# Second layer's adaLN modulation tiles moved earlier: tile places, load order, reduction points and waits

A Trainium2 kernel in raw Bass, reviewed for correctness before it was run.

## The reference

~~~python
import jax, jax.numpy as jnp
from jax import lax
import numpy as np
D_MODEL = 1024
BATCH = 1
SEQ = 256
DEPTH = 2
HEAD_DIM = 64
RMS_EPS = 1e-6
Q_BLOCK = 128
SPARSE_Q_BLOCK = 64
MLA_HEADS = 8
MLA_NOPE = 64
MLA_ROPE = 32
MLA_QK = MLA_NOPE + MLA_ROPE
MLA_V = 64
MLA_Q_RANK = 768
MLA_KV_RANK = 256
ROPE_THETA = 10000.0
MOBA_HEADS = 4
MOBA_BLOCK = 256
MOBA_TOPK = 3
DSA_HEADS = 4
IDX_HEADS = 16
IDX_DIM = 32
DSA_TOPK = 256
D_FF = -(-8 * D_MODEL // (3 * 256)) * 256
IN_WIDTHS = (MLA_Q_RANK, MLA_KV_RANK, MLA_ROPE,
             3 * MOBA_HEADS * HEAD_DIM, 3 * DSA_HEADS * HEAD_DIM,
             IDX_HEADS * IDX_DIM, IDX_DIM, IDX_HEADS, 3 * D_MODEL)
N_IN = sum(IN_WIDTHS)
kernel_name = "hybrid_mla_moba_dsa_gated_block"
def rms_norm(x, g, eps=RMS_EPS):
    xf = x.astype(jnp.float32)
    y = xf * lax.rsqrt(jnp.mean(xf * xf, axis=-1, keepdims=True) + eps)
    return (y * g.astype(jnp.float32)).astype(x.dtype)
def alibi_slopes(n):
    return jnp.asarray([2.0 ** (-8.0 * (i + 1) / n) for i in range(n)], dtype=jnp.float32)
def apply_rope(x, pos):
    half = x.shape[-1] // 2
    freqs = ROPE_THETA ** (-jnp.arange(half, dtype=jnp.float32) / half)
    ang = pos.astype(jnp.float32)[:, None] * freqs[None, :]
    cos, sin = jnp.cos(ang), jnp.sin(ang)
    x1 = x[..., :half].astype(jnp.float32)
    x2 = x[..., half:].astype(jnp.float32)
    return jnp.concatenate([x1 * cos - x2 * sin, x1 * sin + x2 * cos], -1).astype(x.dtype)
def split_columns(proj):
    outs, start = [], 0
    for wdt in IN_WIDTHS:
        outs.append(proj[..., start:start + wdt])
        start += wdt
    return outs
def dense_causal_attention(q, k, v):
    B, H, S, Dqk = q.shape
    scale = Dqk ** -0.5
    kpos = jnp.arange(S)
    def one(i):
        start = i * Q_BLOCK
        qi = lax.dynamic_slice_in_dim(q, start, Q_BLOCK, axis=2)
        qpos = start + jnp.arange(Q_BLOCK)
        s = jnp.einsum('bhqd,bhkd->bhqk', qi, k, preferred_element_type=jnp.float32) * scale
        s = jnp.where(kpos[None, :] <= qpos[:, None], s, -jnp.inf)
        p = jax.nn.softmax(s, axis=-1).astype(v.dtype)
        return jnp.einsum('bhqk,bhkd->bhqd', p, v)
    out = lax.map(one, jnp.arange(S // Q_BLOCK))
    return out.transpose(1, 2, 0, 3, 4).reshape(B, H, S, v.shape[-1])
def moba_attention(q, k, v, slopes):
    B, H, S, Dh = q.shape
    nb = -(-S // MOBA_BLOCK)
    pad = nb * MOBA_BLOCK - S
    k_pad = jnp.pad(k, ((0, 0), (0, 0), (0, pad), (0, 0)))
    v_pad = jnp.pad(v, ((0, 0), (0, 0), (0, pad), (0, 0)))
    kb = k_pad.reshape(B, H, nb, MOBA_BLOCK, Dh)
    vb = v_pad.reshape(B, H, nb, MOBA_BLOCK, Dh)
    k_mean = jnp.mean(kb.astype(jnp.float32), axis=3)
    n_sel = max(1, min(MOBA_TOPK, nb - 1))
    scale = Dh ** -0.5
    slope = slopes[None, :, None, None]
    bi = jnp.arange(B)[:, None, None, None]
    hi = jnp.arange(H)[None, :, None, None]
    blk_off = jnp.arange(MOBA_BLOCK)
    n_keys_sel = n_sel * MOBA_BLOCK
    def one(i):
        start = i * SPARSE_Q_BLOCK
        qi = lax.dynamic_slice_in_dim(q, start, SPARSE_Q_BLOCK, axis=2)
        qpos = start + jnp.arange(SPARSE_Q_BLOCK)
        own = start // MOBA_BLOCK
        k_own = lax.dynamic_slice_in_dim(k_pad, own * MOBA_BLOCK, MOBA_BLOCK, axis=2)
        v_own = lax.dynamic_slice_in_dim(v_pad, own * MOBA_BLOCK, MOBA_BLOCK, axis=2)
        kpos_own = own * MOBA_BLOCK + blk_off
        s_own = (jnp.einsum('bhqd,bhkd->bhqk', qi, k_own, preferred_element_type=jnp.float32) * scale
                 - slope * (qpos[:, None] - kpos_own[None, :]).astype(jnp.float32))
        s_own = jnp.where(kpos_own[None, :] <= qpos[:, None], s_own, -jnp.inf)
        gate = jnp.einsum('bhqd,bhnd->bhqn', qi.astype(jnp.float32), k_mean)
        gate = jnp.where(jnp.arange(nb) < own, gate, -jnp.inf)
        _, idx = lax.top_k(gate, n_sel)
        valid = jnp.repeat(idx < own, MOBA_BLOCK, axis=-1)
        k_sel = kb[bi, hi, idx].reshape(B, H, SPARSE_Q_BLOCK, n_keys_sel, Dh)
        v_sel = vb[bi, hi, idx].reshape(B, H, SPARSE_Q_BLOCK, n_keys_sel, Dh)
        kpos_sel = (idx[..., None] * MOBA_BLOCK + blk_off).reshape(B, H, SPARSE_Q_BLOCK, n_keys_sel)
        s_sel = (jnp.einsum('bhqd,bhqkd->bhqk', qi, k_sel, preferred_element_type=jnp.float32) * scale
                 - slope * (qpos[:, None] - kpos_sel).astype(jnp.float32))
        s_sel = jnp.where(valid, s_sel, -jnp.inf)
        p = jax.nn.softmax(jnp.concatenate([s_sel, s_own], axis=-1), axis=-1).astype(v.dtype)
        return (jnp.einsum('bhqk,bhqkd->bhqd', p[..., :n_keys_sel], v_sel)
                + jnp.einsum('bhqk,bhkd->bhqd', p[..., n_keys_sel:], v_own))
    out = lax.map(one, jnp.arange(S // SPARSE_Q_BLOCK))
    return out.transpose(1, 2, 0, 3, 4).reshape(B, H, S, Dh)
def dsa_attention(q, k, v, iq, ik, iw, slopes):
    B, H, S, Dh = q.shape
    n_keep = min(DSA_TOPK, S // 4)
    scale = Dh ** -0.5
    idx_scale = (IDX_DIM * IDX_HEADS) ** -0.5
    slope = slopes[None, :, None, None]
    kpos = jnp.arange(S)
    bi = jnp.arange(B)[:, None, None]
    def one(i):
        start = i * SPARSE_Q_BLOCK
        qpos = start + jnp.arange(SPARSE_Q_BLOCK)
        qi = lax.dynamic_slice_in_dim(q, start, SPARSE_Q_BLOCK, axis=2)
        iqi = lax.dynamic_slice_in_dim(iq, start, SPARSE_Q_BLOCK, axis=1)
        iwi = lax.dynamic_slice_in_dim(iw, start, SPARSE_Q_BLOCK, axis=1)
        dots = jnp.einsum('bqhd,bsd->bqhs', iqi, ik, preferred_element_type=jnp.float32)
        score = jnp.einsum('bqhs,bqh->bqs', jax.nn.relu(dots), iwi.astype(jnp.float32)) * idx_scale
        score = jnp.where(kpos[None, None, :] <= qpos[None, :, None], score, -jnp.inf)
        _, idx = lax.top_k(score, n_keep)
        valid = idx <= qpos[None, :, None]
        k_sel = k[bi, idx]
        v_sel = v[bi, idx]
        s = (jnp.einsum('bhqd,bqkhd->bhqk', qi, k_sel, preferred_element_type=jnp.float32) * scale
             - slope * (qpos[None, None, :, None] - idx[:, None]).astype(jnp.float32))
        s = jnp.where(valid[:, None], s, -jnp.inf)
        p = jax.nn.softmax(s, axis=-1).astype(v.dtype)
        return jnp.einsum('bhqk,bqkhd->bhqd', p, v_sel)
    out = lax.map(one, jnp.arange(S // SPARSE_Q_BLOCK))
    return out.transpose(1, 2, 0, 3, 4).reshape(B, H, S, Dh)
def token_mixer(h, w_in, g_cq, w_uq, g_ckv, w_ukv, qn_mla, kn_mla, qn_moba, kn_moba,
                qn_dsa, kn_dsa, w_br_a, w_br_b, w_br_c, w_out):
    B, S, _ = h.shape
    pos = jnp.arange(S)
    slopes = alibi_slopes(MOBA_HEADS + DSA_HEADS)
    proj = jnp.einsum('bsd,dn->bsn', h, w_in)
    cq, ckv, kr, qkv_b, qkv_c, iq, ik, iw, gate_logits = split_columns(proj)
    q_a = jnp.einsum('bsr,rn->bsn', rms_norm(cq, g_cq), w_uq).reshape(B, S, MLA_HEADS, MLA_QK)
    kv_a = jnp.einsum('bsr,rn->bsn', rms_norm(ckv, g_ckv), w_ukv).reshape(B, S, MLA_HEADS, MLA_NOPE + MLA_V)
    k_a = jnp.concatenate(
        [kv_a[..., :MLA_NOPE], jnp.broadcast_to(kr[:, :, None, :], (B, S, MLA_HEADS, MLA_ROPE))], axis=-1)
    v_a = kv_a[..., MLA_NOPE:].transpose(0, 2, 1, 3)
    q_a = rms_norm(q_a, qn_mla).transpose(0, 2, 1, 3)
    k_a = rms_norm(k_a, kn_mla).transpose(0, 2, 1, 3)
    q_a = jnp.concatenate([q_a[..., :MLA_NOPE], apply_rope(q_a[..., MLA_NOPE:], pos)], axis=-1)
    k_a = jnp.concatenate([k_a[..., :MLA_NOPE], apply_rope(k_a[..., MLA_NOPE:], pos)], axis=-1)
    y_a = dense_causal_attention(q_a, k_a, v_a).transpose(0, 2, 1, 3).reshape(B, S, MLA_HEADS * MLA_V)
    y_a = jnp.einsum('bsk,kd->bsd', y_a, w_br_a)
    qkv_b = qkv_b.reshape(B, S, 3, MOBA_HEADS, HEAD_DIM)
    q_b = rms_norm(qkv_b[:, :, 0], qn_moba).transpose(0, 2, 1, 3)
    k_b = rms_norm(qkv_b[:, :, 1], kn_moba).transpose(0, 2, 1, 3)
    v_b = qkv_b[:, :, 2].transpose(0, 2, 1, 3)
    y_b = moba_attention(q_b, k_b, v_b, slopes[0::2]).transpose(0, 2, 1, 3).reshape(B, S, MOBA_HEADS * HEAD_DIM)
    y_b = jnp.einsum('bsk,kd->bsd', y_b, w_br_b)
    qkv_c = qkv_c.reshape(B, S, 3, DSA_HEADS, HEAD_DIM)
    q_c = rms_norm(qkv_c[:, :, 0], qn_dsa).transpose(0, 2, 1, 3)
    k_c = rms_norm(qkv_c[:, :, 1], kn_dsa)
    v_c = qkv_c[:, :, 2]
    y_c = dsa_attention(q_c, k_c, v_c, iq.reshape(B, S, IDX_HEADS, IDX_DIM), ik, iw, slopes[1::2])
    y_c = jnp.einsum('bsk,kd->bsd', y_c.transpose(0, 2, 1, 3).reshape(B, S, DSA_HEADS * HEAD_DIM), w_br_c)
    g_a, g_b, g_c = jnp.split(jax.nn.sigmoid(gate_logits), 3, axis=-1)
    merged = g_a * y_a + g_b * y_b + g_c * y_c
    return jnp.einsum('bsd,de->bse', merged, w_out)
def swiglu(h, w_gu, w_down):
    gu = jnp.einsum('bsd,df->bsf', h, w_gu)
    g, u = jnp.split(gu, 2, axis=-1)
    return jnp.einsum('bsf,fd->bsd', jax.nn.silu(g) * u, w_down)
def setup_inputs(seed: int = 0) -> dict:
    key = jax.random.key(seed)
    ks = iter(jax.random.split(key, 32))
    L, D = DEPTH, D_MODEL
    def w(shape, fan_in):
        return jax.random.normal(next(ks), shape, jnp.float32) * fan_in ** -0.5
    def gain(n):
        return 1.0 + 0.02 * jax.random.normal(next(ks), (L, n), jnp.float32)
    return {
        "x": jax.random.normal(next(ks), (BATCH, SEQ, D), jnp.float32),
        "c": jax.random.normal(next(ks), (BATCH, D), jnp.float32),
        "w_ada": w((L, D, 6 * D), D),
        "b_ada": 0.02 * jax.random.normal(next(ks), (L, 6 * D), jnp.float32),
        "norm1": gain(D),
        "w_in": w((L, D, N_IN), D),
        "g_cq": gain(MLA_Q_RANK),
        "w_uq": w((L, MLA_Q_RANK, MLA_HEADS * MLA_QK), MLA_Q_RANK),
        "g_ckv": gain(MLA_KV_RANK),
        "w_ukv": w((L, MLA_KV_RANK, MLA_HEADS * (MLA_NOPE + MLA_V)), MLA_KV_RANK),
        "qn_mla": gain(MLA_QK),
        "kn_mla": gain(MLA_QK),
        "qn_moba": gain(HEAD_DIM),
        "kn_moba": gain(HEAD_DIM),
        "qn_dsa": gain(HEAD_DIM),
        "kn_dsa": gain(HEAD_DIM),
        "w_br_a": w((L, MLA_HEADS * MLA_V, D), MLA_HEADS * MLA_V),
        "w_br_b": w((L, MOBA_HEADS * HEAD_DIM, D), MOBA_HEADS * HEAD_DIM),
        "w_br_c": w((L, DSA_HEADS * HEAD_DIM, D), DSA_HEADS * HEAD_DIM),
        "w_out": w((L, D, D), D),
        "norm2": gain(D),
        "w_gu": w((L, D, 2 * D_FF), D),
        "w_down": w((L, D_FF, D), D_FF),
    }
def reference(x, c, w_ada, b_ada, norm1, w_in, g_cq, w_uq, g_ckv, w_ukv, qn_mla, kn_mla,
              qn_moba, kn_moba, qn_dsa, kn_dsa, w_br_a, w_br_b, w_br_c, w_out, norm2, w_gu, w_down):
    cond = jax.nn.silu(c)
    for l in range(DEPTH):
        mod = jnp.einsum('bd,dn->bn', cond, w_ada[l]) + b_ada[l]
        sh1, sc1, g1, sh2, sc2, g2 = [m[:, None, :] for m in jnp.split(mod, 6, axis=-1)]
        h = rms_norm(x, norm1[l]) * (1.0 + sc1) + sh1
        x = x + g1 * token_mixer(h, w_in[l], g_cq[l], w_uq[l], g_ckv[l], w_ukv[l], qn_mla[l], kn_mla[l],
                                 qn_moba[l], kn_moba[l], qn_dsa[l], kn_dsa[l],
                                 w_br_a[l], w_br_b[l], w_br_c[l], w_out[l])
        h = rms_norm(x, norm2[l]) * (1.0 + sc2) + sh2
        x = x + g2 * swiglu(h, w_gu[l], w_down[l])
    return x
_drawn_inputs = setup_inputs
def setup_inputs(seed=0):
    import zlib
    import numpy as np
    out = dict(_drawn_inputs(seed))
    spreads = {}
    factors = {'g_cq': 8.0,
     'g_ckv': 7.176,
     'qn_mla': 8.0,
     'kn_mla': 8.0,
     'qn_moba': 8.0,
     'kn_moba': 7.447,
     'qn_dsa': 8.0,
     'kn_dsa': 8.0}
    for name, (base, spread) in spreads.items():
        noise = np.random.default_rng([zlib.crc32(name.encode()), seed]).standard_normal(out[name].shape)
        drawn = base * np.exp(spread * noise) if base else spread * noise
        out[name] = __import__('jax').numpy.asarray(drawn.astype(out[name].dtype))
    for name, factor in factors.items():
        out[name] = (out[name] * factor).astype(out[name].dtype)
    return out
~~~

## The kernel before

This version passed the check below.

Parts that the change does not touch are left out, as marked.

~~~python
from contextlib import ExitStack
import numpy as np
import concourse.bass as bass
from concourse import mybir
F32 = mybir.dt.float32
F32R = mybir.dt.float32r
ALU = mybir.AluOpType
ACT = mybir.ActivationFunctionType
AX_X = mybir.AxisListType.X
P = 128
D = 1024
T = 256
DEPTH = 2
KT = D // P
TT = T // P
HD = 64
EPS = 1e-6
ROPE_THETA = 10000.0
A_HEADS, A_NOPE, A_ROPE, A_QK, A_V = 8, 64, 32, 96, 64
Q_RANK, KV_RANK = 768, 256
B_HEADS = C_HEADS = 4
IDX_HEADS, IDX_DIM = 16, 32
N_KEEP = min(256, T // 4)
D_FF = -(-8 * D // (3 * 256)) * 256
C_CKV = Q_RANK
C_KR = C_CKV + KV_RANK
C_B = C_KR + A_ROPE
C_C = C_B + 3 * B_HEADS * HD
C_IQ = C_C + 3 * C_HEADS * HD
C_IK = C_IQ + IDX_HEADS * IDX_DIM
C_IW = C_IK + IDX_DIM
C_G = C_IW + IDX_HEADS
C_BV = C_B + 2 * B_HEADS * HD
C_CV = C_C + 2 * C_HEADS * HD
RING = 3
SLAB = 2048
PA, PB = 2048, C_G - 2048
CB = PB // 3
FG = D_FF // 256
S_A = 0
S_B = S_A + KT
S_GATE0 = S_B + KT
S_UQ = S_GATE0 + 2
S_UKV = S_UQ + 3
S_GATE1 = S_UKV + 1
S_BR = S_GATE1 + 10
S_OUT = S_BR + 4
S_FF = S_OUT + 4
S_DOWN0 = S_FF + 4
S_PAIR = S_DOWN0 + 1
NS = S_PAIR + 3 * (FG - 2) + 1
NEG = -1.0e30
TAKEN = -3.0e38
IDX_SCALE = float((IDX_DIM * IDX_HEADS) ** -0.5)
SLOPES = [2.0 ** (-8.0 * (i + 1) / (B_HEADS + C_HEADS)) for i in range(B_HEADS + C_HEADS)]
R_N1, R_N2, R_GQ, R_GKV = 48, 56, 64, 70
ROWS = 72
SH1, SC1, G1, SH2, SC2, G2 = (KT * j for j in range(6))
ADA = [(SH1 + c, SC1 + c) for c in range(KT)] + [(G1 + c, G1 + c + 1) for c in range(0, KT, 2)] \
    + [(SH2 + c, SC2 + c) for c in range(KT)] + [(G2 + c, G2 + c + 1) for c in range(0, KT, 2)]
A_P, A_B, A_W, A_F = 0, 8, 12, 20
N_ADA = len(ADA)
ADA_SEQ = []
for _l in range(DEPTH):
    _tiles = [(_l, A_B + i) for i in range(12)]
    ADA_SEQ += [(*_tiles[i], i % 3) for i in range(6)] + [(*_tiles[i], i % 2) for i in range(6, 12)]
    _tiles = [(_l, A_F + i) for i in range(4)] + ([(_l + 1, A_P + i) for i in range(8)] if _l + 1 < DEPTH else [])
    ADA_SEQ += [(*t, i % 3) for i, t in enumerate(_tiles)]
K_ID = 0
K_CM = K_ID + P
K_ND = K_CM + P + T
K_COS = K_ND + P + T
K_SIN = K_COS + TT * A_ROPE
K_FAC = K_SIN + TT * A_ROPE
K_ALL = K_FAC + 2 * TT * 2 * B_HEADS
N_GAIN = 2 * A_QK + 4 * HD
def constants():
    t = np.zeros((P, K_ALL), np.float32)
    t[:, K_ID:K_ID + P] = np.eye(P)
    for tok in range(TT):
        q = tok * P + np.arange(P)[:, None]
        k = np.arange(P * (tok + 1))[None, :]
        at = tok * P
        t[:, K_CM + at:K_CM + at + k.size] = np.where(k <= q, 0.0, NEG)
        t[:, K_ND + at:K_ND + at + k.size] = np.where(k <= q, -(q - k), NEG)
        half = A_ROPE // 2
        freqs = np.float32(ROPE_THETA) ** (-np.arange(half, dtype=np.float32) / np.float32(half))
# ... lines 88 to 91 left out
        for kind in range(2):
            for h in range(B_HEADS):
                t[:, K_FAC + kind * 16 + tok * 8 + h] = HD ** -0.5 / SLOPES[2 * h + kind]
                t[:, K_FAC + kind * 16 + tok * 8 + 4 + h] = 1.0
# ... lines 96 to 108 left out
def slab_words(s):
    if S_B <= s < S_GATE0:
        return PB
    return 2 * Q_RANK if S_UQ <= s < S_UKV else SLAB
def gate_slab_no(g):
    return S_GATE0 + g if g < 2 else S_GATE1 + g - 2
def gate_bank(g):
    return 7 - g if g < 2 else g % 3 if g < 6 else g % 2
def gu_slab(i, kg):
    return S_PAIR + 3 * (i - 2) + kg
def down_slab(i):
    return S_DOWN0 if i == 0 else S_PAIR + 3 * (i - 1) + 2 if i < FG - 1 else NS - 1
HEADS = [("b", h) for h in range(B_HEADS)] + [("a", h) for h in range(A_HEADS)] + [("c", h) for h in range(C_HEADS)]
NH = len(HEADS)
def head_slope(kind, h):
    return 1.0 if kind == "a" else SLOPES[2 * h + (kind == "c")]
BR_BANKS = ((4, 6, 2), (0, 2, 4))
PAIR_Y = [4, 5, 0, 1, 2, 3, 6, 7]
GATE_STEPS = [1, 3, 5, 8, 10, 12, 15, 18]
GATE_AT = {GATE_STEPS[2 * i + 1]: 8 + i for i in range(4)}
NORM_BANKS = ((6, 7), (2, 3))
def build(nc, x, c, ada, slabs, vec, gain_rows, const, out):
    with ExitStack() as ctx:
        def sb(name, shape, dt=F32):
            return ctx.enter_context(nc.sbuf_tensor(name, shape, dt))
        def event(name, per_layer):
            return Event(ctx.enter_context(nc.semaphore(name)), per_layer)
# ... lines 136 to 209 left out
        bank = [ctx.enter_context(nc.psum_tensor(f"bank{i}", [P, 512], F32)) for i in range(8)]
# ... lines 211 to 274 left out
        mla_out_d = event("mla_out_d", 4)
        scored = event("scored", NH)
        maxed = event("maxed", NH)
        ttr_done = event("ttr_done", 2 * NH)
# ... lines 279 to 302 left out
        def _(sp):
# ... lines 304 to 327 left out
            for l in range(DEPTH):
                for s in range(KT if l == 0 else 0, NS):
                    if s == S_B:
                        if l:
                            sp.wait_ge(mqk_done.sem, mqk_done.at(l - 1, 2))
                        sp.dma_start(gains[:], gain_rows[l].partition_broadcast(P)).then_inc(gains_in.sem, 16)
                    load(l, s)
            for k in range(0, KT, 2):
                sp.wait_ge(x_done.sem, x_done.at(DEPTH - 1, 8 + k + 2))
                sp.dma_start(out[:, k * T:(k + 2) * T], x_t[:, k:k + 2, :].rearrange("p a t -> p (a t)"))\
                    .then_inc(out_stored.sem, 16)
            sp.wait_ge(out_stored.sem, 16 * KT // 2)
        @block.gpsimd
        def _(pool):
            nc.gpsimd.memset(eps, EPS).then_inc(zeros_ok.sem, 1)
            nc.gpsimd.memset(ones_row, 1.0).then_inc(ones_ok.sem, 1)
            nc.gpsimd.memset(ones[:], 1.0).then_inc(ones_ok.sem, 1)
            nc.gpsimd.memset(kz_t[:], 0.0).then_inc(zeros_ok.sem, 1)
            nc.gpsimd.memset(ikz[:], 0.0).then_inc(zeros_ok.sem, 1)
            def load_ada(n):
                l, tile, place = ADA_SEQ[n]
                before = [i for i in range(n) if ADA_SEQ[i][2] == place]
                pool.wait_ge(ada_used.sem, KT + (before[-1] + 1 if before else 0))
                pool.dma_start(ada_raw[place], ada[l, tile]).then_inc(ada_in[place].sem, 16)
            n = 0
            for l in range(DEPTH):
                for _ in range(10):
                    load_ada(n)
                    n += 1
                pool.wait_ge(scored.sem, scored.at(l, B_HEADS + A_HEADS))
                for _ in range(2):
                    load_ada(n)
                    n += 1
                pool.wait_ge(pv_done.sem, pv_done.at(l, NH))
                for _ in range(12 if l + 1 < DEPTH else 4):
                    load_ada(n)
                    n += 1
        @block.tensor
        def _(pe):
            pe.wait_ge(ones_ok.sem, 1)
            pe.wait_ge(cond_in.sem, 16)
            for m in range(2):
                last = nc.tensor.matmul(bank[m][:, :], ones_row, cond[0:1, 512 * m:512 * (m + 1)], start=True, stop=True)
            last.then_inc(cond_row.sem, 1)
            def busy(n):
                for _ in range(n):
                    nc.tensor.matmul(bank[2][:, 0:T], kz_t[:, 0, 0:P], kz_t[:, 0, :], start=True, stop=True)
            pe.wait_ge(zeros_ok.sem, 2)
            busy(5)
            pe.wait_ge(ones_ok.sem, 2)
            def slab(l, s):
                pe.wait_ge(lo_ready.sem, lo_ready.at(l, s + 1))
                return (l * NS + s) % RING
            def passes(b_out, st_hi, st_lo, mv_hi, mv_lo, start, stop):
# ... lines 382 to 384 left out
            def channel_tile(slot, o, col, offs, act_hi, act_lo, opens, first, final):
                for n, off in enumerate(offs):
                    last = passes(o, w_hi[:, slot, off + col:off + col + P], w_lo[:, slot, off + col:off + col + P],
                                  act_hi[n], act_lo[n], first and opens and n == 0, final and n == len(offs) - 1)
                return last
            def channel_slab(slot, tiles, first, final):
# ... lines 391 to 393 left out
            def norm_sum(l, which, p):
                if l == 0 and which == 0 and p < 2:
                    pe.wait_ge(sqv_done.sem, p + 1)
                else:
                    pe.wait_ge(sq_done.sem, sq_done.at(l, 4 * which + p - 1))
                b = bank[NORM_BANKS[which][0]]
                for kk in range(2):
                    for t in range(TT):
                        at = kk * T + t * P
                        last = nc.tensor.matmul(b[:, t:t + 1], norm_sq[p][:, at:at + P], ones[:, 0:1],
                                                start=(p == 0 and kk == 0 and t == 0), stop=(p == 3 and kk == 1),
                                                skip_group_check=True)
                if p == 3:
# ... lines 407 to 412 left out
            def gate_slab(l, g, tiles=(0, 1)):
                s = gate_slab_no(g)
                slot = slab(l, s)
                if g >= 5:
                    pe.wait_ge(gate_out.sem, gate_out.at(l, g - 2 if g < 8 else g - 1))
                hi, lo = [h_hi[:, k, :] for k in range(KT)], [h_lo[:, k, :] for k in range(KT)]
                last = channel_slab(slot, [(bank[gate_bank(g)][:, m * T:(m + 1) * T], m * P,
# ... lines 420 to 422 left out
            def token_slab(l, s, n_k, k0, width, n_chunk, cw, b0, first, final):
                slot = slab(l, s)
                for t in range(TT):
                    for ch in range(n_chunk):
                        for kk in range(n_k):
# ... lines 428 to 430 left out
                            o = bank[b0 + n_chunk * t + ch][:, 0:cw]
                            nc.tensor.matmul(o, a_hi, w_hi[:, slot, at:at + cw], start=(first and kk == 0), stop=False)
                            nc.tensor.matmul(o, a_lo, w_hi[:, slot, at:at + cw], start=False, stop=False)
                            last = nc.tensor.matmul(o, a_hi, w_lo[:, slot, at:at + cw], start=False,
                                                    stop=(final and kk == n_k - 1))
                last.then_inc(slab_used.sem, 1)
            for l in range(DEPTH):
# ... lines 438 to 557 left out
                def scores(n):
# ... lines 559 to 567 left out
                    nc.tensor.matmul(b[:, 0:P], q[:, 0:P], k[:, 0:P], start=True, stop=True)
                    nc.tensor.matmul(b[:, P:P + T], q[:, P:T], k[:, :], start=True, stop=True).then_inc(scored.sem, 1)
                def turn_p(n):
                    pe.wait_ge(p_ready.sem, p_ready.at(l, n + 1))
# ... lines 572 to 601 left out
                for hf in range(2):
# ... lines 603 to 608 left out
                    s = S_BR + 2 * hf
                    pe.wait_ge(y_lo_done.sem, y_lo_done.at(l, (B_HEADS + A_HEADS) // 2))
                    if hf:
                        pe.wait_ge(gate_out.sem, gate_out.at(l, 12))
# ... lines 613 to 700 left out
        def _(act):
# ... lines 702 to 728 left out
            def norm_scaled(l, which, k):
                act.wait_ge(xr_done.sem, xr_done.at(l, 4 * which + k // 2 + 1))
                if k >= 4:
                    act.wait_ge(hlo_done.sem, hlo_done.at(l, KT * which + k - 3))
                at = (SH2 if which else SH1) + k
                nc.scalar.activation(norm_h[k % 4], norm_x[k % 4], ACT.Identity, bias=mod[:, l, at:at + 1],
                                     scale=coef[:, l, 8 * which + k:8 * which + k + 1]).then_inc(hs_done.sem, 1)
# ... lines 736 to 752 left out
            def pass_a_out(l, n):
                if n < 7:
                    act.wait_ge(pa_done.sem, pa_done.at(l, n + 1))
                else:
                    act.wait_ge(slab_used.sem, slab_used.at(l, S_A + KT))
                at = PB + 512 * (n % 4)
                nc.scalar.activation(proj[:, n // 4, at:at + 512], bank[n][:, :], ACT.Copy).then_inc(chunk_out.sem, 1)
            def pass_b_out(l, n):
                if n < 5:
                    act.wait_ge(pb_done.sem, pb_done.at(l, n + 1))
                else:
                    act.wait_ge(slab_used.sem, slab_used.at(l, S_B + KT))
                at = CB * (n % 3)
                nc.scalar.activation(proj[:, n // 3, at:at + CB], bank[n][:, 0:CB], ACT.Copy).then_inc(chunk_out.sem, 1)
            for l in range(DEPTH):
                if l == 0:
# ... lines 769 to 778 left out
                    for k in range(KT):
# ... lines 780 to 782 left out
                        if k + 1 < KT:
                            hi(0, S_A + k + 1)
                else:
                    norm_std(l, 0)
                    norm_tiles(l, 0)
                    for k in range(2, KT):
                        hi(l, S_A + k)
                hi(l, S_B)
                hi(l, S_B + 1)
                for n in range(8):
                    pass_a_out(l, n)
                hi(l, S_B + 2)
                hi(l, S_B + 3)
                hi(l, S_B + 4)
                act.wait_ge(iq_tp.sem, iq_tp.at(l, 1))
                for j in range(2):
                    nc.scalar.activation(iq_t[:, 2 * j:2 * j + 2, :].rearrange("p a t -> p (a t)"), bank[6 + j][:, :],
                                         ACT.Copy).then_inc(iqt_done.sem, 1)
                hi(l, S_B + 5)
                hi(l, S_B + 6)
                hi(l, S_B + 7)
                hi(l, S_GATE0)
                hi(l, S_GATE0 + 1)
                for n in range(6):
                    pass_b_out(l, n)
                hi(l, S_UQ)
                act.wait_ge(chunk_out.sem, chunk_out.at(l, 14))
                act.wait_ge(ada_used.sem, KT + (24 if l else 0) + 6)
                for m, (c0, n) in enumerate(((0, Q_RANK), (Q_RANK, KV_RANK))):
                    for t in range(TT):
                        if m:
                            act.wait_ge(cq_ss.sem, cq_ss.at(l, t + 1))
                        nc.scalar.activation(acc[:, 1536 + Q_RANK * (t % 2):1536 + Q_RANK * (t % 2) + n],
                                             proj[:, t, c0:c0 + n], ACT.Square,
                                             accum_out=ssc[:, 2 * m + t:2 * m + t + 1]).then_inc(cq_ss.sem, 1)
                act.wait_ge(cq_tp.sem, cq_tp.at(l, 1))
                for k in range(KT):
                    nc.scalar.activation(y_hi[:, k, :], bank[k // 2][:, (k % 2) * T:(k % 2 + 1) * T], ACT.Copy,
                                         scale=cols[:, l, R_GQ + k:R_GQ + k + 1]).then_inc(cq_hi.sem, 1)
                gate_act(l, 0)
                hi(l, S_UQ + 1)
                def pair_squares(kind, base):
                    nc.scalar.activation(acc[:, 0:1024].rearrange("p (t n) -> p t n", t=TT),
                                         proj[:, :, base:base + 512], ACT.Square).then_inc(psq_done.sem, 1)
                pair_squares(0, C_C)
                act.wait_ge(cq_ss.sem, cq_ss.at(l, 4))
                for m, n in ((0, Q_RANK), (1, KV_RANK)):
                    nc.scalar.activation(ssc[:, 2 * m:2 * m + 2], ssc[:, 2 * m:2 * m + 2], ACT.Sqrt, bias=eps,
                                         scale=1.0 / n).then_inc(cq_std.sem, 1)
# ... lines 832 to 869 left out
                act.wait_ge(mss_done.sem, mss_done.at(l, 1))
                nc.scalar.activation(acc[:, 0:1024].rearrange("p (t h d) -> p t h d", t=TT, h=A_HEADS), k_nope,
                                     ACT.Square).then_inc(msq_done.sem, 1)
                nc.scalar.activation(ss16, ss16, ACT.Sqrt, bias=eps, scale=1.0 / A_QK).then_inc(mstd_done.sem, 1)
# ... lines 874 to 881 left out
                for kind in range(2):
                    act.wait_ge(mla_tp.sem, mla_tp.at(l, kind + 1))
                    for b in range(2):
                        m = A_HEADS * kind + 2 * b
                        nc.scalar.activation(qk_t[0:A_QK, m:m + 2, :].rearrange("p a t -> p (a t)"),
                                             bank[4 + b][0:A_QK, :], ACT.Copy).then_inc(mla_out_a.sem, 1)
# ... lines 888 to 933 left out
                def silu_glu(i):
# ... lines 935 to 937 left out
                    else:
                        act.wait_ge(slab_used.sem, slab_used.at(l, (S_FF + 3 if i == 1 else gu_slab(i, 1)) + 1))
                    nc.scalar.activation(silu_g[par], bank[4 + 2 * par][:, :], ACT.Silu).then_inc(silu_done.sem, 1)
                    act.wait_ge(glu_done.sem, glu_done.at(l, i + 1))
# ... lines 942 to 962 left out
        def _(dve):
# ... lines 964 to 977 left out
            def ada_sum(place, l, tile):
                for e, col in enumerate(ADA[tile]):
                    w = place[:, D * e:D * (e + 1)]
                    ins = nc.vector.tensor_tensor_reduce(w, w, cond[:], 1.0, cols[:, l, col:col + 1], ALU.mult, ALU.add,
                                                         mod[:, l, col:col + 1])
                ins.then_inc(ada_used.sem, 1)
            state = {"ada": 0}
            def ada_next(count=1):
                for _ in range(count):
                    n = state["ada"]
                    l, tile, place = ADA_SEQ[n]
                    dve.wait_ge(ada_in[place].sem, 16 * sum(t[2] == place for t in ADA_SEQ[:n + 1]))
                    ada_sum(ada_raw[place], l, tile)
                    state["ada"] = n + 1
            def scale_coef(l, which, k0, n):
                dve.wait_ge(ada_used.sem, KT + state["ada"] if l or which else k0 + 1)
                at, row = (SC2, R_N2) if which else (SC1, R_N1)
                link(nc.vector.scalar_tensor_tensor(out=coef[:, l, 8 * which + k0:8 * which + k0 + n],
                                                    in0=mod[:, l, at + k0:at + k0 + n], scalar=1.0,
# ... lines 997 to 1015 left out
            def norm_tiles(l, which):
                norm_by_token(l, which, 0)
                norm_by_token(l, which, 1)
                for k in range(KT):
                    norm_lo(l, which, k)
                    if k % 2 and k < 4:
                        norm_by_token(l, which, 2 + k // 2)
            dve.wait_ge(x_in[1].sem, 16)
            for l in range(DEPTH):
                if l == 0:
                    for k in range(KT):
                        dve.wait_ge(apro_in[k].sem, 16)
                        ada_sum(ada_pro[k % 7], 0, A_P + k)
                        scale_coef(0, 0, k, 1)
                        dve.sem_inc(coef_done.sem, 1)
                        if k == 0:
                            norm_rs(0, 0)
                            norm_by_token(0, 0, 0)
                            norm_by_token(0, 0, 1)
                        lo(0, S_A + k)
                        norm_lo(0, 0, k)
                        if k in (1, 3):
                            norm_by_token(0, 0, 2 + k // 2)
                else:
                    norm_rs(l, 0)
                    norm_tiles(l, 0)
                    for k in range(2, KT):
                        lo(l, S_A + k)
                lo(l, S_B)
                ada_next()
                lo(l, S_B + 1)
                ada_next()
                dve.wait_ge(chunk_out.sem, chunk_out.at(l, 8))
                for t in range(TT):
                    nc.vector.tensor_copy(ik_rep[:, t, :].rearrange("p (r d) -> p r d", r=4),
                                          proj[:, t, C_IK:C_IK + IDX_DIM].unsqueeze(1).to_broadcast([P, 4, IDX_DIM]))\
                        .then_inc(ikrep_done.sem, 1)
                lo(l, S_B + 2)
                ada_next()
                lo(l, S_B + 3)
                ada_next()
                lo(l, S_B + 4)
                lo(l, S_B + 5)
                ada_next()
                lo(l, S_B + 6)
                lo(l, S_B + 7)
                ada_next()
                dve.wait_ge(ik_tp.sem, ik_tp.at(l, 1))
                for r in range(4):
                    q = slice(32 * r, 32 * r + 32)
                    nc.vector.tensor_copy(ikz[q, r, :], bank[6][q, 0:T]).then_inc(ikz_done.sem, 1)
                lo(l, S_GATE0)
                ada_next()
                lo(l, S_GATE0 + 1)
                ada_next()
                lo(l, S_UQ)
                for k in range(KT):
                    dve.wait_ge(cq_hi.sem, cq_hi.at(l, 2 * (k // 2) + 2))
                    nc.vector.scalar_tensor_tensor(out=y_lo[:, k, :], in0=bank[k // 2][:, (k % 2) * T:(k % 2 + 1) * T],
                                                   scalar=cols[:, l, R_GQ + k:R_GQ + k + 1], in1=y_hi[:, k, :],
                                                   op0=ALU.mult, op1=ALU.subtract).then_inc(cq_lo.sem, 1)
                lo(l, S_UQ + 1)
                ada_next()
                def pair_sums(kind, ss):
                    dve.wait_ge(psq_done.sem, psq_done.at(l, kind + 1))
                    nc.vector.tensor_reduce(ss, acc[:, 0:1024].rearrange("p (m d) -> p m d", d=HD), AX_X, ALU.add)\
                        .then_inc(pss_done.sem, 1)
                pair_sums(0, ss16)
                dve.wait_ge(cq_std.sem, cq_std.at(l, 2))
                nc.vector.reciprocal(ssc, ssc).then_inc(cq_rstd.sem, 1)
                dve.wait_ge(gains_in.sem, gains_in.at(l, 16))
                dve.wait_ge(konst_in.sem, 16)
                kr = proj[:, :, C_KR:C_KR + A_ROPE]
                half = A_ROPE // 2
                cos = konst[:, K_COS:K_COS + TT * A_ROPE].rearrange("p (t d) -> p t d", t=TT)
                sin = konst[:, K_SIN:K_SIN + TT * A_ROPE].rearrange("p (t d) -> p t d", t=TT)
                link(nc.vector.tensor_tensor(krw, kr, kr, ALU.mult))
                link(nc.vector.tensor_reduce(krss, krw, AX_X, ALU.add))
                link(nc.vector.tensor_tensor(kr, kr, gains[:, A_QK + A_NOPE:2 * A_QK].unsqueeze(1)
                                             .to_broadcast([P, TT, A_ROPE]), ALU.mult))
                nc.vector.tensor_tensor(krr, kr, cos, ALU.mult)
                nc.vector.tensor_tensor(krw[:, :, 0:half], kr[:, :, half:], sin[:, :, 0:half], ALU.mult)
                link(nc.vector.tensor_tensor(krw[:, :, half:], kr[:, :, 0:half], sin[:, :, half:], ALU.mult))
                link(nc.vector.tensor_tensor(krr, krr, krw, ALU.add))
                dve.sem_inc(kr_done.sem, 1)
                lo(l, S_UQ + 2)
                ada_next()
                pair_sums(1, ss16b)
                def pair_norm(kind, base, ss, g0, fac):
                    dve.wait_ge(pstd_done.sem, pstd_done.at(l, kind + 1))
                    v = proj[:, :, base:base + 512].rearrange("p t (g d) -> p t g d", d=HD)
                    link(nc.vector.reciprocal(ss, ss))
                    link(nc.vector.tensor_tensor(ss, ss, konst[:, fac:fac + 16], ALU.mult))
                    for m in range(2):
                        gm = gains[:, g0 + HD * m:g0 + HD * (m + 1)].unsqueeze(1).unsqueeze(1)\
                            .to_broadcast([P, TT, 4, HD])
                        ins = nc.vector.tensor_tensor(v[:, :, 4 * m:4 * m + 4, :], v[:, :, 4 * m:4 * m + 4, :], gm,
                                                      ALU.mult)
                    link(ins)
                    nc.vector.tensor_tensor(v, v, ss.rearrange("p (t g) -> p t g", t=TT).unsqueeze(3)
                                            .to_broadcast([P, TT, 8, HD]), ALU.mult).then_inc(pn_done.sem, 1)
                pair_norm(0, C_C, ss16, 2 * A_QK + 2 * HD, K_FAC + 16)
                lo(l, S_UKV)
                for h in range(IDX_HEADS):
                    dve.wait_ge(relu_done.sem, relu_done.at(l, h + 1))
                    if h:
                        dve.wait_ge(idx_acc.sem, idx_acc.at(l, 2 * h))
                    for t, (c0, c1) in enumerate(((0, P), (P, P + T))):
                        wt = proj[:, t, C_IW + h:C_IW + h + 1]
                        if h == 0:
                            ins = nc.vector.tensor_scalar(score[:, c0:c1], relu_b[h % 4][:, c0:c1], wt, None, ALU.mult)
                        else:
                            ins = nc.vector.scalar_tensor_tensor(out=score[:, c0:c1], in0=relu_b[h % 4][:, c0:c1],
                                                                 scalar=wt, in1=score[:, c0:c1], op0=ALU.mult,
# ... lines 1130 to 1139 left out
                def top_keys(t, rounds):
                    v = score[:, 0:P] if t == 0 else score[:, P:P + T]
                    for _ in range(rounds):
                        link(nc.vector.max(top8, v))
# ... lines 1144 to 1157 left out
                qv = q_a.rearrange("p (m d) -> p m d", d=A_QK)
                q4 = q_a.rearrange("p (t h d) -> p t h d", t=TT, h=A_HEADS)
                link(nc.vector.tensor_tensor(qv, qv, gains[:, 0:A_QK].unsqueeze(1).to_broadcast([P, 16, A_QK]), ALU.mult))
                rot = q4[:, :, :, A_NOPE:A_QK]
                ra = acc[:, 1536:2048].rearrange("p (t h d) -> p t h d", t=TT, h=A_HEADS)
                rb = acc[:, 2048:2560].rearrange("p (t h d) -> p t h d", t=TT, h=A_HEADS)
                nc.vector.tensor_tensor(ra, rot, cos.unsqueeze(2).to_broadcast([P, TT, A_HEADS, A_ROPE]), ALU.mult)
                nc.vector.tensor_tensor(rb[:, :, :, 0:half], rot[:, :, :, half:], sin[:, :, 0:half].unsqueeze(2)
                                        .to_broadcast([P, TT, A_HEADS, half]), ALU.mult)
                link(nc.vector.tensor_tensor(rb[:, :, :, half:], rot[:, :, :, 0:half], sin[:, :, half:].unsqueeze(2)
                                             .to_broadcast([P, TT, A_HEADS, half]), ALU.mult))
                link(nc.vector.tensor_tensor(rot, ra, rb, ALU.add))
                dve.wait_ge(msq_done.sem, msq_done.at(l, 2))
                link(nc.vector.tensor_reduce(ss16b, acc[:, 0:1024].rearrange("p (m d) -> p m d", d=A_NOPE), AX_X,
                                             ALU.add))
                sb3 = ss16b.rearrange("p (t h) -> p t h", t=TT)
                nc.vector.tensor_tensor(sb3, sb3, krss.unsqueeze(2).to_broadcast([P, TT, A_HEADS]), ALU.add)\
                    .then_inc(mss_done.sem, 1)
                lo(l, S_GATE1 + 3)
# ... lines 1177 to 1179 left out
                nc.vector.tensor_tensor(qv, qv, ss16.unsqueeze(2).to_broadcast([P, 16, A_QK]), ALU.mult)\
                    .then_inc(mqk_done.sem, 1)
                kv = k_a.rearrange("p (t h d) -> p t h d", t=TT, h=A_HEADS)
                link(nc.vector.tensor_tensor(kv[:, :, :, 0:A_NOPE], k_nope, gains[:, A_QK:A_QK + A_NOPE].unsqueeze(1)
                                             .unsqueeze(1).to_broadcast([P, TT, A_HEADS, A_NOPE]), ALU.mult))
                dve.wait_ge(mstd_done.sem, mstd_done.at(l, 2))
                link(nc.vector.reciprocal(ss16b, ss16b))
                nc.vector.tensor_tensor(kv[:, :, :, 0:A_NOPE], kv[:, :, :, 0:A_NOPE],
                                        sb3.unsqueeze(3).to_broadcast([P, TT, A_HEADS, A_NOPE]), ALU.mult)
                nc.vector.tensor_tensor(kv[:, :, :, A_NOPE:], krr.unsqueeze(2).to_broadcast([P, TT, A_HEADS, A_ROPE]),
                                        sb3.unsqueeze(3).to_broadcast([P, TT, A_HEADS, A_ROPE]), ALU.mult)\
                    .then_inc(mqk_done.sem, 1)
                for g in range(4, 7):
                    lo(l, S_GATE1 + g)
                for kind in range(2):
                    dve.wait_ge(mla_tp.sem, mla_tp.at(l, kind + 1))
                    for b in range(2, 4):
                        m = A_HEADS * kind + 2 * b
                        nc.vector.tensor_copy(qk_t[0:A_QK, m:m + 2, :].rearrange("p a t -> p (a t)"),
                                              bank[4 + b][0:A_QK, :]).then_inc(mla_out_d.sem, 1)
                    if kind == 0:
                        lo(l, S_GATE1 + 7)
                def scores_max(n):
                    kind, h = HEADS[n]
                    mask = {"a": causal, "b": neg_dist, "c": sel_nd[:]}[kind]
                    slope = head_slope(kind, h)
                    dve.wait_ge(scored.sem, scored.at(l, n + 1))
                    if n >= 4:
                        dve.wait_ge(p_tp.sem, p_tp.at(l, n - 3))
                    for t, (c0, c1) in enumerate(((0, P), (P, P + T))):
                        nc.vector.tensor_tensor_reduce(p_sb[n % 4][:, c0:c1], bank[4 + n % 2][:, c0:c1], mask[:, c0:c1],
                                                       1.0, NEG, ALU.add, ALU.max, rowmax[n % 2][:, t:t + 1])\
# ... lines 1212 to 1215 left out
                def normalize(n):
                    dve.wait_ge(exped.sem, exped.at(l, 2 * n + 2))
                    link(nc.vector.reciprocal(rinv[n % 2], rowsum[n % 2]))
                    for t, (c0, c1) in enumerate(((0, P), (P, P + T))):
                        ins = nc.vector.tensor_scalar(p_sb[n % 4][:, c0:c1], p_sb[n % 4][:, c0:c1],
                                                      rinv[n % 2][:, t:t + 1], None, ALU.mult)
                    ins.then_inc(p_ready.sem, 1)
                for n in range(NH + 5):
                    if n < NH:
                        scores_max(n)
                    if 1 <= n <= NH:
                        normalize(n - 1)
                    if 5 <= n < NH + 4 and n % 2:
                        pair = (n - 5) // 2
                        dve.wait_ge(y_hi_done.sem, y_hi_done.at(l, pair + 1))
                        nc.vector.tensor_tensor(y_lo[:, PAIR_Y[pair], :], bank[2 + pair % 2][:, 0:T],
                                                y_hi[:, PAIR_Y[pair], :], ALU.subtract).then_inc(y_lo_done.sem, 1)
                    if n - 2 in GATE_AT:
                        lo(l, gate_slab_no(GATE_AT[n - 2]) + 2)
                    for step in range(2 * n, 2 * n + 2) if n < 5 else range(n + 5, n + 6):
                        if step < 16:
                            top_keys(step // 8, 1)
                    if n == 11:
                        link(nc.vector.tensor_scalar(score[:], score[:], TAKEN / 2, NEG, ALU.is_ge, ALU.mult))
                        link(nc.vector.tensor_tensor(sel_nd[:], score[:], neg_dist, ALU.add))
                    if n in (15, 17):
                        ada_next()
                for hf in range(2):
                    banks = BR_BANKS[hf]
                    for m in range(2):
                        lo(l, S_BR + 2 + 2 * hf + m)
                    dve.wait_ge(slab_used.sem, slab_used.at(l, S_BR + 2 * hf + 1))
                    for q in range(2):
                        nc.vector.scalar_tensor_tensor(out=merged(hf)[:, 512 * q:512 * (q + 1)], in0=gate(2 * hf + q),
                                                       scalar=1.0, in1=bank[banks[0] + q][:, :], op0=ALU.add,
                                                       op1=ALU.mult).then_inc(m_first.sem, 1)
                    dve.wait_ge(m_first.sem, m_first.at(l, 2 * hf + 2))
                    dve.wait_ge(slab_used.sem, slab_used.at(l, S_BR + 2 * hf + 2))
                    for q in range(2):
                        g = 2 * hf + q
                        m_ = merged(hf)[:, 512 * q:512 * (q + 1)]
                        dst = [m_, gate(4 + g), gate(8 + g)]
                        for br in (1, 2):
                            ins = nc.vector.scalar_tensor_tensor(out=dst[br], in0=gate(4 * br + g), scalar=1.0,
                                                                 in1=bank[banks[br] + q][:, :], op0=ALU.add,
                                                                 op1=ALU.mult)
                        link(ins)
# ... lines 1263 to 1296 left out
                def ada_step(i):
                    if l == 0:
                        ada_next(2 if i == 5 else 1)
                    elif 2 <= i < 6:
                        ada_next()
                lo(l, S_FF + 2)
                lo(l, S_FF + 3)
# ... lines 1304 to 1373 left out
_SLABS = ["w_in", "w_uq", "w_ukv", "w_br_a", "w_br_b", "w_br_c", "w_out", "w_gu", "w_down"]
_GAINS = ["qn_mla", "kn_mla", "qn_moba", "kn_moba", "qn_dsa", "kn_dsa"]
def kernel(**inputs):
# ... lines 1377 to 1389 left out
    args = [nc.dram_tensor(n, v.shape, mybir.dt.from_np(v.dtype), kind="ExternalInput").ap() for n, v in arrays.items()]
    out = nc.dram_tensor("out_0_dram", (P, KT * T), F32, kind="ExternalOutput").ap()
# ... lines 1392 to 1396 left out
~~~

## The change

In layer 1 the twelve modulation tiles for G1, SH2 and SC2 are to be reduced early, starting during the pass-A weight splits where the Vector engine has slack, instead of being spread as far as the attention phase. All twelve rotate through three places in that layer, so the GpSimd queue loads them without waiting for `scored`. The Scalar engine waits until the layer's modulation tiles are consumed before it reuses the shared `acc` space. Layer 0 keeps its old schedule.

~~~diff
--- before.py
+++ after.py
@@ -62,9 +62,9 @@
 N_ADA = len(ADA)
 ADA_SEQ = []
 for _l in range(DEPTH):
     _tiles = [(_l, A_B + i) for i in range(12)]
-    ADA_SEQ += [(*_tiles[i], i % 3) for i in range(6)] + [(*_tiles[i], i % 2) for i in range(6, 12)]
+    ADA_SEQ += [(*t, i % 2 if _l == 0 and i >= 6 else i % 3) for i, t in enumerate(_tiles)]
     _tiles = [(_l, A_F + i) for i in range(4)] + ([(_l + 1, A_P + i) for i in range(8)] if _l + 1 < DEPTH else [])
     ADA_SEQ += [(*t, i % 3) for i, t in enumerate(_tiles)]
 K_ID = 0
 K_CM = K_ID + P
@@ -350,15 +350,16 @@
                 pool.wait_ge(ada_used.sem, KT + (before[-1] + 1 if before else 0))
                 pool.dma_start(ada_raw[place], ada[l, tile]).then_inc(ada_in[place].sem, 16)
             n = 0
             for l in range(DEPTH):
-                for _ in range(10):
+                for _ in range(12 if l else 10):
                     load_ada(n)
                     n += 1
-                pool.wait_ge(scored.sem, scored.at(l, B_HEADS + A_HEADS))
-                for _ in range(2):
-                    load_ada(n)
-                    n += 1
+                if l == 0:
+                    pool.wait_ge(scored.sem, scored.at(l, B_HEADS + A_HEADS))
+                    for _ in range(2):
+                        load_ada(n)
+                        n += 1
                 pool.wait_ge(pv_done.sem, pv_done.at(l, NH))
                 for _ in range(12 if l + 1 < DEPTH else 4):
                     load_ada(n)
                     n += 1
@@ -806,9 +807,9 @@
                 for n in range(6):
                     pass_b_out(l, n)
                 hi(l, S_UQ)
                 act.wait_ge(chunk_out.sem, chunk_out.at(l, 14))
-                act.wait_ge(ada_used.sem, KT + (24 if l else 0) + 6)
+                act.wait_ge(ada_used.sem, KT + (24 + 12 if l else 6))
                 for m, (c0, n) in enumerate(((0, Q_RANK), (Q_RANK, KV_RANK))):
                     for t in range(TT):
                         if m:
                             act.wait_ge(cq_ss.sem, cq_ss.at(l, t + 1))
@@ -1040,8 +1041,9 @@
                     norm_rs(l, 0)
                     norm_tiles(l, 0)
                     for k in range(2, KT):
                         lo(l, S_A + k)
+                        ada_next()
                 lo(l, S_B)
                 ada_next()
                 lo(l, S_B + 1)
                 ada_next()
@@ -1058,25 +1060,29 @@
                 lo(l, S_B + 5)
                 ada_next()
                 lo(l, S_B + 6)
                 lo(l, S_B + 7)
-                ada_next()
+                if l == 0:
+                    ada_next()
                 dve.wait_ge(ik_tp.sem, ik_tp.at(l, 1))
                 for r in range(4):
                     q = slice(32 * r, 32 * r + 32)
                     nc.vector.tensor_copy(ikz[q, r, :], bank[6][q, 0:T]).then_inc(ikz_done.sem, 1)
                 lo(l, S_GATE0)
-                ada_next()
+                if l == 0:
+                    ada_next()
                 lo(l, S_GATE0 + 1)
-                ada_next()
+                if l == 0:
+                    ada_next()
                 lo(l, S_UQ)
                 for k in range(KT):
                     dve.wait_ge(cq_hi.sem, cq_hi.at(l, 2 * (k // 2) + 2))
                     nc.vector.scalar_tensor_tensor(out=y_lo[:, k, :], in0=bank[k // 2][:, (k % 2) * T:(k % 2 + 1) * T],
                                                    scalar=cols[:, l, R_GQ + k:R_GQ + k + 1], in1=y_hi[:, k, :],
                                                    op0=ALU.mult, op1=ALU.subtract).then_inc(cq_lo.sem, 1)
                 lo(l, S_UQ + 1)
-                ada_next()
+                if l == 0:
+                    ada_next()
                 def pair_sums(kind, ss):
                     dve.wait_ge(psq_done.sem, psq_done.at(l, kind + 1))
                     nc.vector.tensor_reduce(ss, acc[:, 0:1024].rearrange("p (m d) -> p m d", d=HD), AX_X, ALU.add)\
                         .then_inc(pss_done.sem, 1)
@@ -1098,9 +1104,10 @@
                 link(nc.vector.tensor_tensor(krw[:, :, half:], kr[:, :, 0:half], sin[:, :, half:], ALU.mult))
                 link(nc.vector.tensor_tensor(krr, krr, krw, ALU.add))
                 dve.sem_inc(kr_done.sem, 1)
                 lo(l, S_UQ + 2)
-                ada_next()
+                if l == 0:
+                    ada_next()
                 pair_sums(1, ss16b)
                 def pair_norm(kind, base, ss, g0, fac):
                     dve.wait_ge(pstd_done.sem, pstd_done.at(l, kind + 1))
                     v = proj[:, :, base:base + 512].rearrange("p t (g d) -> p t g d", d=HD)
@@ -1237,9 +1244,9 @@
                             top_keys(step // 8, 1)
                     if n == 11:
                         link(nc.vector.tensor_scalar(score[:], score[:], TAKEN / 2, NEG, ALU.is_ge, ALU.mult))
                         link(nc.vector.tensor_tensor(sel_nd[:], score[:], neg_dist, ALU.add))
-                    if n in (15, 17):
+                    if l == 0 and n in (15, 17):
                         ada_next()
                 for hf in range(2):
                     banks = BR_BANKS[hf]
                     for m in range(2):
~~~

## The check

The check is the build for the chip, then a run in the instruction-level simulator with its race detector on. The run must end, and the outputs must be finite and agree with the reference within bounds. The ways it can end:

A. it passes
B. a data race: two accesses to the same memory (SBUF, PSUM or DRAM) that nothing orders, a PSUM bank conflict among them
C. a semaphore race: a wait that different increments can meet, or an increment or clear that is not ordered with a wait and can change what the wait sees
D. deadlock or hang: instructions wait on each other for ever, whether the build finds the cycle, the simulator stops, or the run times out
E. NaN or inf turns up in an output or on the way
F. wrong values: finite, but they differ from the reference by more than the check allows
G. a read of memory that was never written or still holds another tile's data, or an access out of bounds
H. the build refuses the kernel: no space, an operand or instruction that the hardware rules do not allow, or a check of the builder such as low-precision accumulation
I. the chip stops the program with an error

## The review, before the run

**Sequence and places.** `D_FF` is 2816, so `FG` is 11. `ADA_SEQ` has 24 entries for layer 0 (12 B, 4 F, 8 P of layer 1) and 16 for layer 1 (12 B, 4 F), 40 in all. Layer 0's places do not change. Layer 1's B tiles are n = 24..35 with place `i % 3`. Loader and consumer both read `ADA_SEQ`, so the `ada_in[place]` thresholds agree.

**Pool loads.** Layer 0 issues 10 + 2 + 12 and layer 1 issues 12 + 4, which is 40. Each load waits for the previous user of its place through `KT + (before[-1] + 1 ...)`. For n = 35 (place 2) the previous user is n = 32, so the wait is 8 + 33 = 41. No place is overwritten in flight, and two DMAs on one place's semaphore never overlap.

**Place 2 against `acc`.** The ACT wait ahead of the squares into `acc[:, 1536 + ...]` suggests that this place shares that space. The old code kept place 2 out of tiles 6..11 for that reason. The new code uses it for n = 32 and n = 35, so ACT has to wait for all twelve. `KT + (24 + 12 if l else 6)` parses as 8 + 36 = 44 for layer 1 and 14 for layer 0. The 44 is the right threshold for safety, and n = 35 loads no earlier than the old second refill of place 2 did. No new race appears.

**Increments of `ada_used`.** `ada_sum` gives one per tile, eight of them from the prologue. Layer 0 on the Vector engine:
- Ten calls run from S_B to S_UQ+2 and two at n = 15 and 17.
- `ada_step` gives twelve if it runs for i = 0..10, with two at i = 5.

The total is 24. The call sites of `ada_step` are hidden, but the old program fixes this number. Layer 1 used 12 + 4, and 24 + 16 fills the 40 entries exactly, so the hidden lines have no room for another call. `ada_used` therefore enters layer 1 at 32.

**Layer 1 after the change, in Vector order:**
- `for k in range(2, KT)` with `ada_next()` makes 6 calls, reaching 38.
- S_B, S_B+1, S_B+2, S_B+3 and S_B+5 make 5 calls, reaching 43.
- S_B+7, S_GATE0, S_GATE0+1, S_UQ+1, S_UQ+2 and n = 15, 17 are all under `if l == 0` or `l == 0 and`, so they add none.

That is eleven tiles, not twelve. Entry n = 35 is loaded, but no call consumes it before `ada_step`. Gating S_B+7 removed the sixth call of the S_B group.

**The consequence.** In layer 1 ACT runs `hi(l, S_UQ)`, passes the `chunk_out` wait and stops at `act.wait_ge(ada_used.sem, ...)` with threshold 44. The semaphore is at 43. The Vector engine goes on through `lo(l, S_UQ)` to `dve.wait_ge(cq_hi.sem, ...)`. `cq_hi` is incremented by ACT's `y_hi` copies, which come after the blocked wait. Its next `ada_next` is in `ada_step`, far beyond that wait. ACT waits for the Vector engine and the Vector engine waits for ACT. Pool is parked at `pv_done.at(1, NH)`, and PE cannot reach that point without the two.

The old threshold in layer 1 was 8 + 24 + 6 = 38, which the call after S_B+7 met exactly. That supports the count.

**Other points.**
- The new calls in the S_A loop make no cycle: tile n = 27 needs only n = 24 consumed, and the Vector engine has done that by then.
- Shapes, dtypes and the reduction itself are unchanged, so the build has nothing new to refuse.
- With a threshold of 43 the tile for SH2+7 and SC2+7 would miss norm 2 and one G2 tile would never be reduced, giving wrong or unwritten `mod` columns. The hang comes first.

Least trusted place: the number of layer-1 `ada_next` calls against the ACT wait of 44.

A 2%, B 2%, C 1%, D 92%, E 0.5%, F 1%, G 1%, H 0.5%, I 0%.

Forecast: D.

## The result

The version deadlocked.

~~~text
DeadlockException: Deadlock detected!
simulate(): machine quiescent with 28 timeline(s) still parked — deadlock:
  core 0 I-256: parked on SemWait { wait: SyncWait { sync_type: semaphore, id: 123, ant_name: Some("lo_ready"), wait_mode: sem_ge_imm, wait_value: Some(93), wait_reg: None }, receive_overhead_ns: 0 }
  core 0 I-4484: parked on SemWait { wait: SyncWait { sync_type: semaphore, id: 152, ant_name: Some("cq_lo"), wait_mode: sem_ge_imm, wait_value: Some(16), wait_reg: None }, receive_overhead_ns: 12 }
  core 0 I-448: parked on SemWait { wait: SyncWait { sync_type: semaphore, id: 184, ant_name: Some("pv_done"), wait_mode: sem_ge_imm, wait_value: Some(32), wait_reg: None }, receive_overhead_ns: 8 }
  core 0 I-8230: parked on DeviceAcquire { device: Engine { engine: Activation, component: WAIT_STAGE }, role: OTHER, parts: DeviceParts { mask: 65535, mode: 0 } }
  core 0 I-8230: parked on SemWait { wait: SyncWait { sync_type: semaphore, id: 128, ant_name: Some("ada_used"), wait_mode: sem_ge_imm, wait_value: Some(44), wait_reg: None }, receive_overhead_ns: 8 }
  core 0 I-8231: parked on DeviceAcquire { device: Engine { engine: Activation, component: WAIT_STAGE }, role: OTHER, parts: DeviceParts { mask: 65535, mode: 0 } }
  core 0 I-8233: parked on DeviceAcquire { device: Engine { engine: Activation, component: WAIT_STAGE }, role: OTHER, parts: DeviceParts { mask: 65535, mode: 0 } }
  core 0 I-8235: parked on DeviceAcquire { device: Engine { engine: Activation, component: WAIT_STAGE }, role: OTHER, parts: DeviceParts { mask: 65535, mode: 0 } }
  core 0 I-8237: parked on DeviceAcquire { device: Engine { engine: Activation, component: WAIT_STAGE }, role: OTHER, parts: DeviceParts { mask: 65535, mode: 0 } }
  core 0 I-8238: parked on DeviceAcquire { device: Engine { engine: Activation, component: WAIT_STAGE }, role: OTHER, parts: DeviceParts { mask: 65535, mode: 0 } }
  core 0 I-8239: parked on DeviceAcquire { device: Engine { engine: Activation, component: WAIT_STAGE }, role: OTHER, parts: DeviceParts { mask: 65535, mode: 0 } }
  core 0 I-8240: parked on DeviceAcquire { device: Engine { engine: Activation, component: WAIT_STAGE }, role: OTHER, parts: DeviceParts { mask: 65535, mode: 0 } }
  core 0 I-8241: parked on DeviceAcquire { device: Engine { engine: Activation, component: ISSUE_QUEUE }, role: OTHER, parts: DeviceParts { mask: 65535, mode: 0 } }
  core 0 I-9718: parked on SemWait { wait: SyncWait { sync_type: semaphore, id: 151, ant_name: Some("cq_hi"), wait_mode: sem_ge_imm, wait_value: Some(10), wait_reg: None }, receive_overhead_ns: 7 }
[cut]
~~~

## The repair

A later version passed the same check. Against the failing version:

~~~diff
--- before.py
+++ after.py
@@ -1037,18 +1037,19 @@
                         norm_lo(0, 0, k)
                         if k in (1, 3):
                             norm_by_token(0, 0, 2 + k // 2)
                 else:
                     norm_rs(l, 0)
                     norm_tiles(l, 0)
                     for k in range(2, KT):
                         lo(l, S_A + k)
                         ada_next()
+                    ada_next()
                 lo(l, S_B)
                 ada_next()
                 lo(l, S_B + 1)
                 ada_next()
                 dve.wait_ge(chunk_out.sem, chunk_out.at(l, 8))
                 for t in range(TT):
                     nc.vector.tensor_copy(ik_rep[:, t, :].rearrange("p (r d) -> p r d", r=4),
                                           proj[:, t, C_IK:C_IK + IDX_DIM].unsqueeze(1).to_broadcast([P, 4, IDX_DIM]))\
                         .then_inc(ikrep_done.sem, 1)
~~~

## Why

**The fault.** In layer 1 the change asks ACT to wait for more consumed tiles than the Vector engine delivers before its `cq_hi` wait on ACT. The new wait is `act.wait_ge(ada_used.sem, KT + (24 + 12 if l else 6))`, which is 8 + 36 = 44 in layer 1.

`ada_sum` increments `ada_used` once per tile. Eight prologue tiles and the 24 entries of layer 0 bring it to 32 before layer 1. Layer 0's 24 rests partly on `ada_step`, whose call sites are left out. The total of 40 entries and the unchanged layer-0 schedule support it.

The Vector engine's layer-1 calls up to `lo(l, S_UQ)` are:
- `for k in range(2, KT)` with the new `ada_next()`: six, reaching 38.
- After S_B, S_B+1, S_B+2, S_B+3 and S_B+5: five, reaching 43.
- After S_B+7, S_GATE0 and S_GATE0+1: none, because each is now under `if l == 0:`.

The change added six calls. It gated five that stand up to `pair_sums(1, ss16b)` and the two at n = 15 and 17, which is seven. The old layer 1 made twelve B-tile calls; the new one makes eleven.

**The cycle.** On ACT the order is `hi(l, S_UQ)`, the `chunk_out` wait, the wait for 44, the squares into `acc`, the `cq_tp` wait, then the `y_hi` copies that increment `cq_hi`. On the Vector engine it is `lo(l, S_UQ)`, then `dve.wait_ge(cq_hi.sem, cq_hi.at(l, 2 * (k // 2) + 2))`. The next shown call that can raise `ada_used` in layer 1 is inside `ada_step`, far below.

ACT waits for a 44th increment that lies behind the Vector engine's `cq_hi` wait. The Vector engine waits for copies that lie behind ACT's wait.

**The message.** It shows `ada_used` waiting for 44, with several later Activation instructions parked at that engine's wait stage. It shows `cq_hi` waiting for 10. Layer 0's copies give 8, so 10 is the k = 0 wait of layer 1. `pv_done` at 32 matches Pool's `pv_done.at(l, NH)` in layer 1, with 16 heads per layer.

`cq_lo` at 16 follows, since the Vector engine raises it only after the `cq_hi` wait. With `NS` = 73, `lo_ready` at 93 is 73 + 20, which fits slab S_UQ+1 of layer 1. That split also comes after the blocked loop. The parked lines with these two values do not name their engine.

**The repair.** One line is added: `ada_next()` after the S_A loop in the `else` branch. Layer 1 then makes 7 + 5 = 12 calls before `lo(l, S_UQ)`, and `ada_used` reaches 44 without needing anything that ACT does after its wait for 44; the earlier `chunk_out` wait on ACT is met by copies ahead of it. The added call takes entry 30 in place 0, whose load needs entry 27 consumed; the loop before it has done that. The version with this line passed.

This is a cure. The threshold stays at 44, all twelve tiles are reduced, and four entries remain for `ada_step`, which has four layer-1 calls if it runs for i = 2 to 5. Lowering the threshold to 43 (not run) would release this wait, but entry 35, in place 2, would still be unreduced when ACT writes `acc`. It would also leave one entry of the sequence unconsumed. The rest of the repair diff is context.

**Not settled.** The value 43 is counted from code; the tool does not print it. That place 2 shares space with `acc` is inferred, because the definition of `ada_raw` is left out.

## On a chip

The same wait could not be met on a chip: the code gives `ada_used` no 44th increment ahead of the Vector engine's own wait, so the kernel would hang (not run). The Trainium skill's page on debugging hangs names an unsatisfiable set of semaphore waits as a cause of kernel hangs, and says that an execute which outlives its limit comes back as `NRT_TIMEOUT` or, if an overflow bit reads as set, as status 1204.

## The review in hindsight

The review was right. The deciding step was to list every `ada_next()` that layer 1 still executes and compare the sum with the new threshold: "That is eleven tiles, not twelve." It then placed both waits in code order, and the tool's 44 on `ada_used` and wait on `cq_hi` match it. Checking that the old threshold, 38, was met exactly by the call after S_B+7 supported the starting value of 32.

One omission lies in the aside on a threshold of 43. It names only wrong or unwritten `mod` columns. The review had already inferred that place 2 shares space with `acc`, so it should also have named entry 35 being overwritten or raced by ACT's squares. The forecast does not depend on this.

## What to carry to other kernels

When work is moved between points of a schedule, count the calls added and the calls removed separately for each trip of the outer loop; here six came in and seven went out. Then compare the semaphore's value at the producer's next blocking wait, not its final total, with every raised threshold. If the missing increment stands behind a wait that the waiting engine can meet only after its own wait, the two deadlock. When the threshold itself is right, one cure is to add the missing producer step, or move it, ahead of that wait.
